# A change to a kernel

A Trainium2 kernel in raw Bass. Each change is traced through the code before it is run; then its result is given, and at the end why.

## The inputs

From the reference program:

~~~python
D_MODEL = 1024
BATCH = 1
SEQ = 256
DEPTH = 2
N_MIXERS = 2
N_META = 16
GRID_W = 64
NA_KH = 8
NA_KW = 16
NA_HEADS = 16
NA_HEAD_DIM = D_MODEL // NA_HEADS
DA_HEADS = 8
DA_HEAD_DIM = D_MODEL // (2 * DA_HEADS)
T5_BUCKETS = 32
T5_MAX_DIST = 128
Q_BLOCK = 128
D_FF = int(math.ceil(8 * D_MODEL / 3 / 128)) * 128
FFN_RES = 0.5
RMS_EPS = 1e-6
N_A_LAYERS = (DEPTH + 1) // 2
N_B_LAYERS = DEPTH // 2
DEPTH_2 = 1
MIX_WIDTH = D_MODEL
ATT_HEADS = 8
ATT_HEAD_DIM = 64
ATT_W = ATT_HEADS * ATT_HEAD_DIM
ROPE_DIM = ATT_HEAD_DIM // 4
ROPE_THETA = 500000.0
MOBA_BLOCK = 256
MOBA_TOPK = 3
Q_BLOCK_2 = 64
MLSTM_HEADS = 4
MLSTM_QK_DIM = 64
MLSTM_V_DIM = 128
ML_QK_W = MLSTM_HEADS * MLSTM_QK_DIM
ML_V_W = MLSTM_HEADS * MLSTM_V_DIM
MLSTM_CHUNK = 64
D_FF_2 = 4 * D_MODEL
EPS = 1e-6
IN_SPLITS = (ATT_W, ATT_W, ATT_W, ML_QK_W, ML_QK_W, ML_V_W, ML_V_W, MLSTM_HEADS, MLSTM_HEADS)
IN_WIDTH = 3 * ATT_W + 2 * ML_QK_W + 2 * ML_V_W + 2 * MLSTM_HEADS
_drawn_inputs = setup_inputs
def setup_inputs(seed=0):
    out = dict(first_inputs(seed))
    for name, value in second_inputs(seed + 1).items():
        if name != "x":
            out[name + "_2"] = value
    return out
def setup_inputs(seed=0):
    import zlib
    import numpy as np
    out = dict(_drawn_inputs(seed))
    spreads = {}
    factors = {'da_subln_g': 3.53,
     'g_mix_pre_2': 3.539,
     'b_igate_2': 64.0,
     'g_mlstm_out_2': 74.02,
     'g_mix_post_2': 16.738,
     'g_mlp_pre_2': 54.027,
     'g_mlp_post_2': 80.216}
    for name, (base, spread) in spreads.items():
        noise = np.random.default_rng([zlib.crc32(name.encode()), seed]).standard_normal(out[name].shape)
        drawn = base * np.exp(spread * noise) if base else spread * noise
        out[name] = __import__('jax').numpy.asarray(drawn.astype(out[name].dtype))
    for name, factor in factors.items():
        out[name] = (out[name] * factor).astype(out[name].dtype)
    return out
~~~

## The kernel

This version passes the check below. Parts that the changes do not touch are left out, as marked.

~~~python
import math
from contextlib import ExitStack
import numpy as np
import concourse.bass as bass
from concourse import mybir
ALU = mybir.AluOpType
ACT = mybir.ActivationFunctionType
AX_X = mybir.AxisListType.X
F32 = mybir.dt.float32
F32R = mybir.dt.float32r
I32 = mybir.dt.int32
P = 128
D = 1024
DC = D // P
NX = 256
NM = 16
NT = NX + NM
FF = 2816
FC = FF // P
FF2 = 4096
EPS = 1e-6
SCALE = 0.125
GRID_W, GRID_H, NA_KH, NA_KW = 64, 4, 8, 16
# ... lines 24 to 28 left out
PANEL_COLS = 256
CW = PANEL_COLS
SLOTS = 4
FFN_PARTS = ((0, 6), (6, 5), (11, 6), (17, 5))
MLP_PARTS = ((0, 8), (8, 8), (16, 8), (24, 8))
FULL = 8
G_NORM = 0
G_NA_BQKV = 96
G_NA_BO = 120
# ... lines 38 to 40 left out
G_MLP_POST = 152
G_MLSTM = 160
G_SUBLN = 164
G_COLS = 165
SUBS = [
    (0, 8, 0.5, NT, NT), (16, 24, 1.0, NT, NT), (32, 40, 0.5, NT, NT),
    (48, 56, 0.5, NT, NT), (64, 72, 1.0, NT, NX), (80, 88, 0.5, NX, NX),
    (G_MIX_PRE, G_MIX_POST, 1.0, NX, NX), (G_MLP_PRE, G_MLP_POST, 1.0, NX, NX),
]
NA, DA, MIX, MLP = 1, 4, 6, 7
# ... lines 51 to 62 left out
        self.p0, self.a0, self.panels, self.groups = panel, group, panels, groups
# ... lines 64 to 73 left out
    for panels, groups in shapes:
# ... lines 75 to 77 left out
PHASES = phases()
# ... lines 79 to 87 left out
    ph = PHASES[phase_index]
# ... lines 89 to 92 left out
def program(nc, A, out):
    with ExitStack() as ctx:
        def sem(name):
            return ctx.enter_context(nc.semaphore(name))
        start = (nc.sbuf_base + 63) // 64 * 64
        cursor = [start]
        def sb(name, shape, dt=F32, at=None):
            cur = cursor if at is None else at
            t = nc.alloc_sbuf_tensor_at(name, shape, dt, offset=cur[0])
            cur[0] += (4 * int(np.prod(shape[1:])) + 63) // 64 * 64
            return t
        w_lo = sb("w_lo", [P, SLOTS, FULL * CW], F32R, [cursor[0]])
        raw = sb("raw", [P, SLOTS, FULL * CW])
        w_hi = sb("w_hi", [P, SLOTS, FULL * CW], F32R)
# ... lines 107 to 111 left out
        y_at = cursor[0]
        y = sb("y", [P, DC, NT])
        z = sb("z", [P, 2, 2, 2, NT])
        z_at = cursor[0] - 8 * NT * 4
        sq_at = cursor[0]
# ... lines 117 to 119 left out
        sd = sb("sd", [P, NT])
        floor = sb("floor", [P, NT])
        gains = sb("gains", [P, G_COLS])
        ident = sb("ident", [P, P])
# ... lines 124 to 127 left out
        row_recip = sb("row_recip", [P, 32])
# ... lines 129 to 132 left out
        stat = sb("stat", [P, 4, 16])
        na_mask = sb("na_mask", [P, GRID_W])
        region = cursor[0]
        bias_at = region + 2 * FC * NT * 4
        end = bias_at + 32 * NT * 4
# ... lines 138 to 142 left out
        mlp_hi = sb("mlp_hi", [P, FF2 // P, NX], F32R, c)
        mlp_lo = sb("mlp_lo", [P, FF2 // P, NX], F32R, c)
# ... lines 145 to 150 left out
        cosined = sb("cosined", [P, DC, NX], F32, c)
        c = [x_hi_at]
        na_probs = sb("na_probs", [P, 16, NT], F32, c)
        c = [sq_at]
        gathered = sb("gathered", [P, 2, 2, P], F32, c)
        c = [x_lo_at]
        da_mix = sb("da_mix", [P, 2, NT], F32, c)
        da_turned = sb("da_turned", [P, 2, 3 * P], F32, c)
# ... lines 159 to 166 stand in the diff
        rpb_in = sb("rpb_in", [16, BAND_ROWS, BAND_W], F32, c)
        meta_in = sb("meta_in", [16, NM], F32, c)
        bands = sb("bands", [16, BANDS], F32, c)
        assert c[0] <= z_at
        c = [end]
        line = sb("line", [8, 2 * NT - 1 - NM], F32, c)
        assert c[0] <= nc.sbuf_usable_end
        c = [region]
        proj = sb("proj", [P, 24, NT], F32, c)
        v_rows = sb("v_rows", [P, 2, D], F32, c)
        v_meta = sb("v_meta", [NM, D], F32, c)
# ... lines 178 to 226 left out
        acc = ctx.enter_context(nc.psum_tensor("acc", [P, 2, 2, 512], F32))
        aux = ctx.enter_context(nc.psum_tensor("aux", [P, 4, 512], F32))
        acc_flat = acc[:, :, :, :].rearrange("p a b n -> p (a b) n")
# ... lines 230 to 236 left out
        w_lo_ready = sem("w_lo_ready")
        panel_used = sem("panel_used")
        acc_free = sem("acc_free")
        x_hi_ready = sem("x_hi_ready")
        x_ready = sem("x_ready")
        h_ready = sem("h_ready")
        half_done = sem("half_done")
        spread_ready = sem("spread_ready")
        h_scaled = sem("h_scaled")
# ... lines 246 to 248 left out
        sd_ready = sem("sd_ready")
# ... lines 250 to 254 left out
        hid_ready = sem("hid_ready")
# ... lines 256 to 271 left out
        lam_full = sem("lam_full")
        lam_step = sem("lam_step")
        lam_exp = sem("lam_exp")
        mix_full = sem("mix_full")
        gate_full = sem("gate_full")
# ... lines 277 to 287 stand in the diff
            mixers[k] = {n: sem(f"{tag}_{n}") for n in (
                "proj", "v_turned", "vm_turned", "v_copied", "v_copied_act", "vm_copied", "scores", "logits", "probs", "turned",
                "turned_copied", "turned_rest", "pv", "evicted", "stats", "weighted", "mixed", "o_step", "o_turned", "sd")}
        meta_scores = sem("meta_scores")
        meta_step = sem("meta_step")
# ... lines 293 to 325 left out
        def rows(w):
            return w.rearrange("(k p) n -> p k n", p=P)
        def source(phase_index, i, j):
            k, second = divmod(phase_index, 2)
            k0, nk = parts_of(phase_index)[j]
            if k in (NA, DA, MIX):
                first = {NA: A["na_w_qkv"][0], DA: A["da_w_qkv"][0], MIX: A["w_in_2"][0]}[k]
                last = {NA: A["na_w_o"][0], DA: A["da_w_o"][0], MIX: A["w_out_2"][0]}[k]
                if second:
                    return rows(last)[:, :, bass.ds(i * 4 * CW + j * CW, CW)]
# ... lines 336 to 342 stand in the diff
                return rows(A["ffn_w_down"][layer, half])[:, k0:k0 + nk, bass.ds(i * CW, CW)]
            w = A["ffn_w_up" if j % 2 else "ffn_w_gate"][layer, half]
            return rows(w)[:, :, bass.ds(i * 2 * CW + (j // 2) * CW, CW)]
        def attention_units(k):
            units = []
            if k == NA:
                for u in range(32):
                        t, hd = u // 2 % 2, u // 4 * 2 + u % 2
                        q = slice(64 * (hd % 2), 64 * (hd % 2) + 64)
                        o = acc_flat[:, 2 * t + hd // 8, 64 * (hd % 8):64 * (hd % 8) + 64]
# ... lines 353 to 365 left out
        def da_unit(u):
            t, hd, half = u // 16, u // 2 % 8, u % 2
# ... lines 368 to 377 left out
        V_SRC = {NA: list(range(16, 24)), DA: list(range(16, 24)), MIX: [8, 9, 10, 11, 16, 17, 18, 19]}
        def wait(eng, s, value):
            if isinstance(value, int) and value <= 0:
                return
            eng.wait_ge(s, value)
        block = ctx.enter_context(nc.Block())
        @block.sync
        def _(sp):
            def load(phase_index, i, j):
                ph = PHASES[phase_index]
                p = i * 4 + (ph.p0 + j)
# ... lines 389 to 395 stand in the diff
            sp.dma_start(gain_rows2[:, :], A["vectors"]).then_inc(in_full, 16)
            sp.dma_start(x_rows[:, :, :], A["x"][0].rearrange("(t p) d -> p t d", p=P)).then_inc(in_full, 16)
            sp.dma_start(meta_rows[:, :], A["meta_tokens"]).then_inc(in_full, 16)
            def tables_out():
                sp.wait_ge(bands_turned, 1)
                sp.dma_start(band_dram, bands[:, :]).then_inc(band_full, 16)
                sp.wait_ge(line_copied, 2)
                sp.dma_start(line_dram, line[:, :]).then_inc(line_full, 16)
# ... lines 404 to 410 left out
            def da_bias_in(hd):
                sp.dma_start(da_bias[:, hd, :, NM:NT],
                             bass.AP(line_dram.tensor, hd * reach, [[1, P], [P, 2], [1, NX]])).then_inc(da_bias_full, 16)
# ... lines 414 to 416 left out
            def value_blocks_in():
                sp.wait_ge(blocks_zeroed, 1)
                sp.wait_ge(mixers[NA]["vm_copied"], 1)
# ... lines 420 to 423 left out
            def between(n, panel):
# ... lines 425 to 427 left out
                if n == 5:
                    if panel == 0:
                        sp.wait_ge(line_full, 16)
                        sp.wait_ge(h_ready, DC * (NA + 2))
                    if panel < 8:
                        da_bias_in(panel)
                if n == 11 and panel == 0:
                    sp.wait_ge(h_ready, DC * (DA + 2))
                    for dst, src in ((causal[:, :], A["causal"]), (causal_t[:, :], A["causal_t"]),
                                     (rotate[:, :], A["rotate"]), (pick[:, :], A["pick"]), (freq[:, :], A["freq"]),
                                     (pos_i[:, :], A["positions_2"][0].partition_broadcast(P)),
                                     (tail[:, :, :], rows(A["w_in_2"][0])[:, :, 3072:3080])):
                        sp.dma_start(dst, src).then_inc(mix_full, 16)
# ... lines 441 to 446 stand in the diff
                    for i in range(2, 5):
                        for j in range(4):
                            load(n, i, j)
                            if i > 2:
                                diagonals_in(4 * i + j - 12)
                        if i == 2:
                            tables_out()
                            sp.wait_ge(band_full, 16)
                            for t in range(2):
                                sp.dma_start(na_bias[:, :, t, 0:NM],
                                             band_dram[:, BANDS - NM:BANDS].partition_broadcast(P)).then_inc(mask_full, 16)
                    first = 5
                if n in (1, 5, 11):
                    for panel in range(ph.panels):
                        load(n, panel // 4, panel % 4)
                        between(n, panel)
                elif bodies - first > 1:
                    with sp.Fori(first, bodies) as i:
                        for j in range(4):
                            load(n, i, j)
                elif bodies > first:
                    for j in range(4):
                        load(n, first, j)
                for j in range(ph.panels % 4):
# ... lines 471 to 482 stand in the diff
        @block.tensor
        def _(pe):
            def product(o, wh, wl, xh, xl, first, last):
                nc.tensor.matmul(o, wh, xh, start=first, stop=False)
                nc.tensor.matmul(o, wh, xl, start=False, stop=False)
                return nc.tensor.matmul(o, wl, xh, start=False, stop=last)
            def chunk(o, slot, q, xh, xl, k, first, last):
                for m in range(2):
                    w = slice(q * CW + m * P, q * CW + m * P + P)
                    mm = product(o[:, m, :], w_hi[:, slot, w], w_lo[:, slot, w], xh[:, k, :], xl[:, k, :], first, last)
                return mm
            def panel(n, i, j, free, o, chunks, first, last, rhs_hi, rhs_lo, wait_rhs, halfway=None, at=4, inside=None):
                p = i * 4 + (PHASES[n].p0 + j)
                pe.wait_ge(w_lo_ready, p + 1)
                if free is not None:
                    wait(pe, acc_free, free)
                for q, k in enumerate(chunks):
# ... lines 500 to 504 left out
                    mm = chunk(o[:, :, 0:rhs_hi.shape[2]], (PHASES[n].p0 + j) % SLOTS, q, rhs_hi, rhs_lo, k,
                               first and q == 0, last and q == len(chunks) - 1)
                mm.then_inc(panel_used, 1)
            def last_panel(k_, free, chunks, only, rhs_hi, rhs_lo):
# ... lines 509 to 514 left out
                for m in range(2):
                    for q, k in enumerate(chunks):
# ... lines 517 to 519 left out
                        mm = product(acc[:, 1, m, 0:tokens], w_hi[:, p % SLOTS, w], w_lo[:, p % SLOTS, w], rhs_hi[:, k, :],
# ... lines 521 to 523 left out
            def first_panels(k_, tokens):
                n = 2 * k_
                ph = PHASES[n]
                for k in range(DC):
# ... lines 528 to 538 left out
                    for j in range(2):
                        for m in range(2):
                            w = slice(k * CW + m * P, k * CW + m * P + P)
                            mm = nc.tensor.matmul(banks(n, 0, j)[:, m, 0:tokens], w_hi[:, (ph.p0 + j) % SLOTS, w],
# ... lines 543 to 579 left out
            def from_heads(k_, tokens):
# ... lines 581 to 586 left out
                last_panel(k_, ph.a0 + 2, range(8), True, x_hi[:, :, 0:tokens], x_lo[:, :, 0:tokens])
            def down(k_, units_before, rhs_hi, rhs_lo, parts, chunks_per_unit):
                n = 2 * k_ + 1
                ph = PHASES[n]
                def ready(k):
                    if k % chunks_per_unit == 0:
                        pe.wait_ge(hid_ready, units_before + k // chunks_per_unit + 1)
                for g in range(4):
                    for j, (k0, nk) in enumerate(parts):
                        if (g, j) == (3, 3):
                            last_panel(k_, None, range(k0, k0 + nk), False, rhs_hi, rhs_lo)
# ... lines 598 to 603 stand in the diff
                for half in range(2):
                    mm = nc.tensor.matmul(ps_sum[:, 0:tokens], ones[:, :], sq_sum[:, half, 0:tokens],
                                          start=half == 0, stop=half == 1)
                mm.then_inc(sum_ready, 1)
            def sum_most(k_, tokens):
                pe.wait_ge(sq_added, additions(2 * k_ + 1) + 3)
                pe.wait_ge(sd_ready, 2 * k_ + 1)
# ... lines 611 to 623 left out
            def turn_values(k, b):
# ... lines 625 to 631 left out
                for c in (2 * b, 2 * b + 1):
# ... lines 633 to 641 left out
                    for t in range(2):
                        tr = nc.tensor.transpose(aux[:, b, NX * (c % 2) + P * t:NX * (c % 2) + P * t + P],
                                                 proj[:, src, P * t:P * t + P], ident[:, :])
                tr.then_inc(s["v_turned"], 1)
                if b == 3 and k != MIX:
                    pe.wait_ge(s["v_copied"], 2)
                    for c, src in enumerate(V_SRC[k]):
                        tr = nc.tensor.transpose(aux[0:NM, c // 4, P * (c % 4):P * (c % 4) + P],
                                                 proj[:, src, NX:NT], ident[:, :])
                    tr.then_inc(s["vm_turned"], 1)
            def attention(k, between=None):
# ... lines 653 to 655 left out
                for step in range(n + 2):
# ... lines 657 to 666 left out
                    if step < n:
                        u = step
                        q, kk, w, bias, v0, vw, nb, rest, o = units[u]
# ... lines 670 to 874 left out
            for k in range(8):
# ... lines 876 to 878 left out
                if k == NA:
                    s = mixers[NA]
                    def meta_part(step):
                        if step == 2:
                            for hd in range(16):
                                q = slice(64 * (hd % 2), 64 * (hd % 2) + 64)
                                mm = nc.tensor.matmul(
# ... lines 886 to 888 left out
                        if step == 6:
                            pe.wait_ge(meta_step, 5)
                            for g in range(2):
                                tr = nc.tensor.transpose(acc_flat[:, 3, NM * g:NM * g + NM], meta_probs[:, 8 * g:8 * g + 8, :],
                                                         ident[0:NM, 0:NM])
                            tr.then_inc(meta_turn, 1)
                        if step == 8:
                            pe.wait_ge(meta_copied, 1)
                            pe.wait_ge(blocks_full, 16 * 16)
                            for g in range(2):
                                mm = nc.tensor.matmul(acc_flat[0:NM, 1 + 2 * g, :], meta_turned[:, g, :], v_blocks[:, g, :],
# ... lines 900 to 908 left out
                if k == MIX:
# ... lines 910 to 916 left out
                    for t in range(2):
                        nc.tensor.transpose(cols[:, 4 * t:4 * t + 4], gate[6][:, P * t:P * t + P], ident[0:4, 0:4])
                        tr = nc.tensor.transpose(cols[:, 8 + 4 * t:12 + 4 * t], gate[10][:, P * t:P * t + P], ident[0:4, 0:4])
                    tr.then_inc(cols_turned, 1)
                    pe.wait_ge(s["v_copied_act"], 2)
                    for step in range(5):
                        if step < 4:
                            hd = step
                            wait(pe, ml_w, hd - 1)
# ... lines 926 to 938 left out
                        if step >= 1:
                            hd = step - 1
                            pe.wait_ge(ml_w, hd + 1)
                            o = acc_flat[:, hd, :]
# ... lines 943 to 945 left out
                                             start=True, stop=False)
                            nc.tensor.matmul(o[:, NX:NX + P + 1], wt[:, hd % 2, NX:3 * P], v_ml[:, 1, hd, 0:P + 1],
                                             start=False, stop=True).then_inc(ml_pv, 1)
                    attention(k, rope_part)
                    turn_heads(k, False)
# ... lines 951 to 970 stand in the diff
                if isinstance(i, int):
                    n, local = next_panel(n, i * 4 + j)
                    i, j = divmod(local, 4)
                ph = PHASES[n]
                slot = (ph.p0 + j) % SLOTS
                size = parts_of(n)[j % 4][1] * CW // pieces
                w = slice(piece * size, piece * size + size)
                if piece == 0:
                    act.wait_ge(raw_full[slot], (i + ((ph.p0 + j) // 4 + 1)) * 16)
                ins = nc.scalar.activation(w_hi[:, slot, w], raw[:, slot, w], ACT.Copy)
                if piece == pieces - 1:
                    ins.then_inc(w_hi_ready, 1)
            def square(event, pair, src, tokens, bias=None):
                if pair == 0:
                    wait(act, sum_ready, event)
# ... lines 986 to 990 left out
                if bias is None:
                    nc.scalar.activation(dst, src, ACT.Square).then_inc(sq_ready, 1)
                else:
                    nc.scalar.activation(dst[:, 0, :], src[:, 0, :], ACT.Square, bias=bias[0])
                    nc.scalar.activation(dst[:, 1, :], src[:, 1, :], ACT.Square, bias=bias[1]).then_inc(sq_ready, 1)
            def square_half(k, m):
# ... lines 997 to 1003 left out
                bias = gains[:, G_NA_BO + 6 + m:G_NA_BO + 7 + m] if k == NA else 0.0
# ... lines 1005 to 1010 left out
            def deviation(k, tokens):
                act.wait_ge(sum_ready, 2 * k + 2)
                act.wait_ge(rstd_ready, 2 * k + 1)
                nc.scalar.activation(sd[:, 0:tokens], ps_post[:, 0:tokens], ACT.Sqrt, bias=eps[:, 0:1], scale=1.0 / D)\
                    .then_inc(sd_ready, 1)
                if k < MLP:
                    nc.scalar.activation(floor[:, 0:tokens], ps_post[:, 0:tokens], ACT.Identity, bias=eps[:, 1:2],
                                         scale=EPS / D).then_inc(floor_ready, 1)
            def deviation_in(k, tokens):
                if k == 0:
                    act.wait_ge(sum_ready, 1)
                    nc.scalar.activation(floor[:, 0:tokens], ps_sum[:, 0:tokens], ACT.Sqrt, bias=eps[:, 0:1], scale=1.0 / D)\
                        .then_inc(sd_ready, 1)
                else:
                    act.wait_ge(variance_ready, k)
                    nc.scalar.activation(floor[:, 0:tokens], floor[:, 0:tokens], ACT.Sqrt).then_inc(sd_ready, 1)
            def high_part(k, c):
                g0, _, _, tokens, _ = SUBS[k]
                act.wait_ge(h_ready, DC * k + c + 1)
                nc.scalar.activation(x_hi[:, c, 0:tokens], h[:, c, 0:tokens], ACT.Copy,
                                     scale=gains[:, g0 + c:g0 + c + 1]).then_inc(x_hi_ready, 1)
            def split_first(behind):
                tokens = SUBS[0][3]
                for c in range(DC):
                    high_part(0, c)
                behind()
                for pair in range(4):
                    square(0, pair, h[:, 2 * pair:2 * pair + 2, 0:tokens], tokens)
            def boundary(k):
                tokens = SUBS[k][4]
# ... lines 1041 to 1048 stand in the diff
                    if c % 2:
                        high(n, 0, 2, c // 2, 4)
                        square(n, c // 2, h[:, c - 1:c + 1, 0:tokens], tokens)
                high(n, 0, 3)
                deviation_in(k + 1, tokens)
                if k + 1 not in (NA, DA, MIX, MLP):
                    load_table(ACT.Silu)
            def bodies(n, step):
                ph = PHASES[n]
                total = ph.panels // 4
                loop_to = total if n % 2 == 0 and n // 2 not in (NA, DA, MIX) else 1
# ... lines 1060 to 1068 left out
                for j in range(ph.panels % 4):
                    step(total, j)
            def output_steps(n, k):
                tokens = SUBS[k][4]
                groups_of = PHASES[n].panels // PHASES[n].groups
                last = PHASES[n].panels - 1
                def step(i, j):
# ... lines 1076 to 1082 stand in the diff
                        square(2 * k + 1, g, acc[:, g % 2, :, 0:tokens], tokens, bias)
                    if local <= last - 2:
                        high(n, i, j + 2)
# ... lines 1086 to 1092 stand in the diff
                s = mixers[k]
                units = attention_units(k)
                n = len(units)
                for u in range(n + 1):
                    if between is not None:
                        between(u)
                    if u < n:
                        w = units[u][2]
                        act.wait_ge(s["logits"], u + 1)
                        wait(act, s["turned"], u - 1)
                        nc.scalar.activation(probs[:, u % 2, 0:w], logits[:, u % 2, 0:w], ACT.Exp, scale=-1.0,
                                             bias=neg_max[:, u:u + 1], accum_out=row_sums[:, u:u + 1])\
                            .then_inc(s["probs"], 1)
                    if u >= 1 and units[u - 1][7]:
                        v = u - 1
                        act.wait_ge(s["turned_copied"], v + 1)
                        wait(act, s["pv"], v - 1)
                        nc.scalar.activation(turned[0:NM, v % 2, 2 * P:3 * P], aux[0:NM, 2 + v % 2, 2 * P:3 * P],
                                             ACT.Copy).then_inc(s["turned_rest"], 1)
            def na_attention(between):
                s = mixers[NA]
                for u in range(4, 32):
                    between(u)
                    if u == 4:
                        act.wait_ge(panel_used, PHASES[2 * NA].p0 + 12)
                    na_exp(u)
            def na_exp(u):
# ... lines 1120 to 1123 left out
                    nc.scalar.activation(na_prob(u), logits[:, u % 2, :], ACT.Exp, scale=-1.0,
                                         bias=neg_max[:, u:u + 1], accum_out=row_sums[:, u:u + 1]).then_inc(s["probs"], 1)
            def da_exp(step):
                s = mixers[DA]
                for u in (2 * step, 2 * step + 1):
# ... lines 1129 to 1131 left out
                    nc.scalar.activation(da_probs[:, u % 4, :], logits[:, u % 2, :], ACT.Exp, scale=-1.0,
                                         bias=neg_max[:, u:u + 1], accum_out=row_sums[:, u:u + 1])\
                        .then_inc(s["probs"], 1)
            def da_attention():
                s = mixers[DA]
                def evict(idx):
# ... lines 1138 to 1140 left out
                    squares = sq[:, :, :, :].rearrange("p a b n -> p (a b n)")
# ... lines 1142 to 1213 left out
            for k in range(8):
# ... lines 1215 to 1217 left out
                if k in (NA, DA, MIX):
                    s = mixers[k]
                    def step(i, j):
# ... lines 1221 to 1234 left out
                        if k == NA:
                            a = i * 4 + (ph.a0 + j)
                            act.wait_ge(acc_free, a + 1)
                            for m in range(2):
                                col = (2 - i) * 8 + 2 * j + m
                                ins = nc.scalar.activation(
                                    proj[:, col, :], z[:, j % 2, 0, m, :], ACT.Identity,
                                    bias=gains[:, G_NA_BQKV + col:G_NA_BQKV + col + 1])
# ... lines 1243 to 1256 left out
                    if k == DA:
                        da_attention()
                        nc.scalar.activation(stat[:, 1, :], stat[:, 0, :], ACT.Sqrt, bias=eps[:, 0:1],
                                             scale=1.0 / P).then_inc(s["sd"], 1)
                        for c in range(8):
                            act.wait_ge(s["o_turned"], c + 1)
                            nc.scalar.activation(x_hi[:, c, 0:NX], aux[:, c % 4, 0:NX], ACT.Copy,
                                                 scale=gains[:, G_SUBLN:G_SUBLN + 1]).then_inc(x_hi_ready, 1)
                    if k == MIX:
                        for hd in range(4):
# ... lines 1267 to 1269 left out
                            nc.scalar.activation(ex[:, hd % 2, 0:NX], ex[:, hd % 2, 0:NX], ACT.Exp,
                                                 bias=r_col[:, 0, hd:hd + 1])
                            nc.scalar.activation(ex[:, hd % 2, NX:3 * P], ex[:, hd % 2, NX:3 * P], ACT.Exp,
                                                 bias=r_col[:, 1, hd:hd + 1]).then_inc(ml_exp, 1)
                        attention(k)
                        act.wait_ge(ml_norm, 5)
                        nc.scalar.activation(stat[:, 1, 0:8], stat[:, 0, 0:8], ACT.Sqrt, bias=eps[:, 0:1],
                                             scale=1.0 / P).then_inc(s["sd"], 1)
                        high(n, 2, 5)
                        for c in range(8):
# ... lines 1280 to 1285 left out
                            nc.scalar.activation(x_hi[:, c, 0:NX], src, ACT.Copy).then_inc(x_hi_ready, 1)
# ... lines 1287 to 1296 left out
                else:
                    before = ffns.index(k) * FC // 2
                    def step(i, j):
                        split(n, i, j)
                        a, u, unit = i * 4 + (ph.a0 + j), j // 2, i * 2 + (before + j // 2)
                        if j % 2 == 0:
                            act.wait_ge(acc_free, a + 1)
                            nc.scalar.activation(z[:, u, 0, :, 0:tokens], z[:, u, 0, :, 0:tokens], ACT.Silu)\
                                .then_inc(silu_ready, 1)
                        else:
                            act.wait_ge(hidf_ready, unit + 1)
                            nc.scalar.activation(hid_hi[:, bass.ds(i * 4 + (j // 2) * 2, 2), 0:tokens],
                                                 z[:, u, 1, :, 0:tokens], ACT.Copy).then_inc(hid_hi_ready, 1)
# ... lines 1310 to 1322 stand in the diff
                if isinstance(i, int):
                    n, local = next_panel(n, i * 4 + j)
                    i, j = divmod(local, 4)
                ph = PHASES[n]
                slot = (ph.p0 + j) % SLOTS
                w = slice(0, parts_of(n)[j % 4][1] * CW)
                dve.wait_ge(w_hi_ready, i * 4 + (ph.p0 + j + 1))
                nc.vector.tensor_tensor(w_lo[:, slot, w], raw[:, slot, w], w_hi[:, slot, w].bitcast(F32), ALU.subtract)\
                    .then_inc(w_lo_ready, 1)
            def reciprocal(k, tokens):
                dve.wait_ge(sd_ready, 2 * k + 1)
                nc.vector.reciprocal(rstd[:, 0, 0:tokens], floor[:, 0:tokens]).then_inc(rstd_ready, 1)
                dve.wait_ge(rstd_ready, max(2 * k, 1))
            def low_part(k, c):
                g0, _, _, tokens, _ = SUBS[k]
                dve.wait_ge(x_hi_ready, SPLIT_IN[k] + c + 1)
                nc.vector.scalar_tensor_tensor(
                    out=x_lo[:, c, 0:tokens], in0=h[:, c, 0:tokens], scalar=gains[:, g0 + c:g0 + c + 1],
                    in1=x_hi[:, c, 0:tokens].bitcast(F32), op0=ALU.mult, op1=ALU.subtract).then_inc(x_ready, 1)
            def add_squares(event, pair, tokens):
                dve.wait_ge(sq_ready, squares_before(event) + pair + 1)
                wait(dve, sq_added, additions(event) + pair - 1)
                nc.vector.tensor_tensor(sq_sum[:, :, 0:tokens], sq_sum[:, :, 0:tokens], sq[:, pair % 2, :, 0:tokens],
                                        ALU.add).then_inc(sq_added, 1)
# ... lines 1347 to 1352 left out
            def scale_h(k, c0, c1):
                tokens = SUBS[k][4]
                s = sd[:, 0:tokens].unsqueeze(1).broadcast_to([P, c1 - c0, tokens])
                nc.vector.tensor_tensor(h[:, c0:c1, 0:tokens], h[:, c0:c1, 0:tokens], s, ALU.mult).then_inc(scaled_ready, c1 - c0)
            def add_y(k, c0, c1):
                tokens = SUBS[k][4]
                dve.wait_ge(scaled_ready, DC * k + c1)
                nc.vector.tensor_tensor(h[:, c0:c1, 0:tokens], h[:, c0:c1, 0:tokens], y[:, c0:c1, 0:tokens], ALU.add)\
                    .then_inc(h_ready, c1 - c0)
            def residual(k):
                tokens = SUBS[k][4]
                for m in range(2):
                    dve.wait_ge(sq_ready, squares_before(2 * k + 1) + 4 + m)
                    ins = scaled_y(k, 6 + m, acc[:, 1, m, 0:tokens], tokens)
                ins.then_inc(acc_free, 1)
                dve.wait_ge(sd_ready, 2 * k + 2)
                scale_h(k, 0, 1)
                add_y(k, 0, 1)
                scale_h(k, 1, 2)
                add_y(k, 1, 2)
                if k < MLP:
                    low_part(k + 1, 0)
                for q in range(1, 4):
# ... lines 1376 to 1384 stand in the diff
                    if k < MLP:
                        low_part(k + 1, 2 * q - 1)
                if k == MLP:
                    return
                low_part(k + 1, 6)
                low_part(k + 1, 7)
                low(2 * k + 2, 0, 2)
                for pair in range(1, 4):
                    add_squares(2 * k + 2, pair, SUBS[k + 1][3])
                low(2 * k + 2, 0, 3)
            def variance(k, tokens):
                dve.wait_ge(sum_ready, 2 * k + 1)
                dve.wait_ge(floor_ready, k)
                nc.vector.scalar_tensor_tensor(out=floor[:, 0:tokens], in0=ps_sum[:, 0:tokens], scalar=1.0 / D,
                                               in1=floor[:, 0:tokens], op0=ALU.mult, op1=ALU.add).then_inc(variance_ready, 1)
            def unscale_h(k, part):
                tokens = SUBS[k][3]
                if part == 0:
                    nc.vector.reciprocal(rstd[:, 1, 0:tokens], sd[:, 0:tokens]).then_inc(rstd_ready, 1)
# ... lines 1404 to 1409 left out
                nc.vector.tensor_tensor(h[:, c, 0:tokens], h[:, c, 0:tokens], spread(1, tokens), ALU.mult)\
                    .then_inc(h_scaled, 1)
# ... lines 1412 to 1428 left out
            def evacuate(n, i, j, tokens, dst, p, factor=None):
                dve.wait_ge(panel_used, p + 1)
# ... lines 1431 to 1436 left out
                ins.then_inc(acc_free, 1)
            def bodies(n, step):
# ... lines 1439 to 1450 left out
                for j in range(ph.panels % 4):
                    step(total, j)
            def output_steps(n, k):
                ph = PHASES[n]
                tokens = SUBS[k][4]
                groups_of = ph.panels // ph.groups
# ... lines 1457 to 1463 stand in the diff
                            ins = scaled_y(k, 2 * g + m, acc[:, g % 2, m, 0:tokens], tokens)
                        ins.then_inc(acc_free, 1)
                    if local <= last - 2:
                        low(n, i, j + 2)
                    if local == last - 2 and k < MLP:
                        low(n, i, j + 3)
                        low(n, i, j + 4)
                    if k == 0 and local in (4, 6, 9, 11):
# ... lines 1472 to 1478 stand in the diff
                dve.wait_ge(bias_full[g], 16 * 16)
                dve.wait_ge(mask_full, 16 * 3)
                for hd in range(4 * g, 4 * g + 4):
                    b = na_bias[:, hd, :, NM:NT].rearrange("p t (y x) -> p t y x", y=4)
                    nc.vector.tensor_tensor(b, b, na_mask[:, :].unsqueeze(1).unsqueeze(1).broadcast_to([P, 2, 4, GRID_W]),
                                            ALU.add).then_inc(masked, 2)
# ... lines 1485 to 1490 left out
            def attention(k, between=None):
# ... lines 1492 to 1494 left out
                for u in range(n + 1):
                    if between is not None:
                        between(u)
                    if u < n:
                        q, kk, w, bias, v0, vw, nb, rest, o = units[u]
                        dve.wait_ge(s["scores"], u + 1)
                        wait(dve, s["probs"], u - 1)
# ... lines 1502 to 1519 left out
            def da_logits(u):
                s = mixers[DA]
                q, kk, bias = da_unit(u)
# ... lines 1523 to 1723 left out
            for k in range(8):
# ... lines 1725 to 1909 left out
                elif k == MLP:
                    def step(i, j):
# ... lines 1912 to 1917 left out
                        dve.wait_ge(acc_free, a + 1)
                        zz = z[:, j % 2, 0, :, 0:NX]
                        nc.vector.scalar_tensor_tensor(out=z[:, j % 2, 1, :, 0:NX], in0=zz, scalar=0.0, in1=zz,
                                                       op0=ALU.max, op1=ALU.mult).then_inc(hidf_ready, 1)
                        dve.wait_ge(hid_hi_ready, u + 1)
                        dst = bass.ds(i * 8 + 2 * j, 2)
                        nc.vector.tensor_tensor(mlp_lo[:, dst, :], z[:, j % 2, 1, :, 0:NX], mlp_hi[:, dst, :].bitcast(F32),
                                                ALU.subtract).then_inc(hid_ready, 1)
                    bodies(n, step)
                else:
                    before = ffns.index(k) * FC // 2
                    def step(i, j):
# ... lines 1930 to 1935 left out
                        if j % 2:
                            dve.wait_ge(silu_ready, unit + 1)
                            dve.wait_ge(acc_free, a + 1)
                            up = z[:, u, 1, :, 0:tokens]
                            nc.vector.tensor_tensor(up, up, z[:, u, 0, :, 0:tokens], ALU.mult).then_inc(hidf_ready, 1)
                            dve.wait_ge(hid_hi_ready, unit + 1)
                            dst = bass.ds(i * 4 + (j // 2) * 2, 2)
                            nc.vector.tensor_tensor(hid_lo[:, dst, 0:tokens], up, hid_hi[:, dst, 0:tokens].bitcast(F32),
                                                    ALU.subtract).then_inc(hid_ready, 1)
                    bodies(n, step)
# ... lines 1946 to 1955 stand in the diff
                for pair in range(1, 3):
                    pool.wait_ge(sq_ready, squares_before(event) + pair + 1)
                    wait(pool, sq_added, additions(event) + pair - 1)
                    nc.gpsimd.tensor_tensor(sq_sum[:, :, 0:tokens], sq_sum[:, :, 0:tokens],
                                            sq[:, pair % 2, :, 0:tokens], ALU.add).then_inc(sq_added, 1)
                pool.wait_ge(sq_added, additions(event) + 2)
                nc.gpsimd.tensor_tensor(sq_sum[:, 0, 0:tokens], sq_sum[:, 0, 0:tokens], sq_sum[:, 1, 0:tokens],
                                        ALU.add).then_inc(sq_added, 1)
            for k in range(8):
# ... lines 1965 to 1973 left out
                if k == MIX:
# ... lines 1975 to 1983 left out
                                            ALU.subtract).then_inc(tail_step, 1)
                    pool.wait_ge(rope_sin, 2)
                    pool.wait_ge(acc_free, PHASES[2 * k].a0 + 12)
                    for m in range(4):
# ... lines 1988 to 1994 stand in the diff
    nf = np.maximum(n, 1).astype(np.float32)
    large = 8 + (np.log(nf / np.float32(8)) / np.float32(math.log(16)) * np.float32(8)).astype(np.int32)
    large = np.minimum(large, 15)
    return np.where(rel > 0, 16, 0) + np.where(n < 8, n, large)
def shape_constants():
# ... lines 2000 to 2002 left out
    first = np.clip(col - NA_KW // 2, 0, GRID_W - NA_KW)
    inside = (col[None, :] >= first[:, None]) & (col[None, :] < first[:, None] + NA_KW)
# ... lines 2005 to 2028 left out
def kernel(**inputs):
# ... lines 2030 to 2035 left out
    A = {name: nc.dram_tensor(f"in_{name}", a.shape, mybir.dt.from_np(a.dtype), kind="ExternalInput").ap()
# ... lines 2037 to 2041 left out
~~~

## The check

Each version is built for the chip and then run in the instruction-level simulator with its race detector on. The run must end, and the outputs must be finite and agree with the reference within bounds. A version can fail by a data race, a semaphore race, a deadlock, NaN or inf, wrong values, a read of memory that it has not written, or a refusal by the build. The simulator fills memory that was never written with NaN and refuses most reads of bytes that still belong to an earlier tile. The race detector takes semaphore waits and drains, with what follows from them, as order. Queue order serves between TensorE's matmuls and transposes, except in the row-tile case below; on another engine it does not order a compute instruction's write after an earlier compute instruction's read, whatever the distance. It also counts as data races, when nothing orders them, two engines on one PSUM bank and 32-partition quadrant, reads included; two matmuls from different row tiles of one tiling mode into one bank and quadrant; and two Pool instructions in which different Q7 cores both read or both write the same 16 partitions, the cores being counted from each operand's start partition. A wait on an engine's compute instruction covers its earlier compute instructions. Most reads of SBUF or PSUM bytes last written under another tensor's name are refused, padding included.

## Change 1, to the kernel above

~~~diff
--- before.py
+++ after.py
@@ -159,8 +159,15 @@
         c = [z_at + 2 * NT * 4]
         da_probs = sb("da_probs", [P, 4, NT], F32, c)
         assert c[0] <= z_at + 8 * NT * 4
-        c = [region]
+        c = [region + 2 * (FF2 // P) * NX * 4]
         out_rows = sb("out_rows", [P, 2, D], F32, c)
+        scaled_rows = sb("scaled_rows", [P, 2, D], F32, c)
+        assert c[0] <= end
+        c = [y_at]
+        gain_wide = sb("gain_wide", [P, D], F32, c)
+        assert c[0] <= z_at
+        c = [sq_at]
+        squares = sb("squares", [P, 512], F32, c)
         c = [y_at]
         onehot = sb("onehot", [32, 2 * NT - 1 - NM], F32, c)
         table = sb("table", [32, 8], F32, c)
@@ -277,11 +284,15 @@
         table_loaded = sem("table_loaded")
         floor_ready = sem("floor_ready")
         variance_ready = sem("variance_ready")
-        sd_turned = sem("sd_turned")
-        rows_ready = sem("rows_ready")
         out_turned = sem("out_turned")
         out_copied = sem("out_copied")
-        out_copied_dve = sem("out_copied_dve")
+        gain_full = sem("gain_full")
+        quarter_done = sem("quarter_done")
+        quarter_square = sem("quarter_square")
+        quarter_scaled = sem("quarter_scaled")
+        row_bias = sem("row_bias")
+        row_sd = sem("row_sd")
+        row_rstd = sem("row_rstd")
         out_full = sem("out_full")
         mixers = {}
         for k, tag in ((NA, "na"), (DA, "da"), (MIX, "mix")):
@@ -336,7 +347,7 @@
                 return rows(first)[:, :, bass.ds(i * -1024 + (2048 + j * CW), CW)]
             if k == MLP:
                 if second:
-                    return rows(A["w_down_2"][0])[:, k0:k0 + nk, bass.ds(i * CW, CW)]
+                    return rows(A["w_down_2"][0])[:, bass.ds(i * 8 + 2 * j, 2), :]
                 return rows(A["w_up_2"][0])[:, :, bass.ds(i * 4 * CW + j * CW, CW)]
             layer, half = divmod([0, 2, 3, 5].index(k), 2)
             if second:
@@ -389,7 +400,8 @@
                 slot = (ph.p0 + j) % SLOTS
                 nk = parts_of(phase_index)[j][1]
                 wait(sp, panel_used, p - 3)
-                sp.dma_start(raw[:, slot, 0:nk * CW].rearrange("p (k n) -> p k n", n=CW),
+                width = D if phase_index == 2 * MLP + 1 else CW
+                sp.dma_start(raw[:, slot, 0:nk * CW].rearrange("p (k n) -> p k n", n=width),
                              source(phase_index, i, j)).then_inc(raw_full[slot], 16)
             sp.dma_start(ident[:, :], A["ident"]).then_inc(in_full, 16)
             sp.dma_start(gain_rows[:, :], A["norm_g"].rearrange("l j (c p) -> (l j c) p", p=P)).then_inc(in_full, 16)
@@ -441,6 +453,10 @@
             for n, ph in enumerate(PHASES):
                 bodies = ph.panels // 4
                 first = 0
+                if n == 2 * MLP + 1:
+                    sp.wait_ge(h_ready, DC * (MIX + 2))
+                    sp.dma_start(gain_wide[:, :], A["vectors"][G_MLP_POST - 96:G_MLP_POST - 96 + DC, :]
+                                 .rearrange("c p -> (c p)").partition_broadcast(P)).then_inc(gain_full, 16)
                 if n == 0:
                     for j in range(8):
                         load(n, j // 4, j % 4)
@@ -471,12 +487,9 @@
                     load(n, bodies, j)
                 if n == 2 * NA + 1:
                     value_blocks_in()
-            for b in range(2):
-                for t in range(2):
-                    if t == 1 and b == 1:
-                        sp.wait_ge(out_copied_dve, 1)
-                    else:
-                        sp.wait_ge(out_copied, 2 * b + t + 1)
+            for t in range(2):
+                for b in range(2):
+                    sp.wait_ge(out_copied, 2 * t + b + 1)
                     sp.dma_start(out[0, P * t:P * t + P, 512 * b:512 * b + 512], out_rows[:, t, 512 * b:512 * b + 512])\
                         .then_inc(out_full, 16)
             sp.wait_ge(out_full, 64)
@@ -598,6 +611,41 @@
                         else:
                             panel(n, g, j, ph.a0 + g - 1 if j == 0 else None, acc[:, g % 2, :, :], range(k0, k0 + nk), j == 0,
                                   j == 3, rhs_hi, rhs_lo, ready if g == 0 else lambda k: None)
+            def row_products(slot, kk, k, t, b, first, last):
+                o = aux[:, 2 * t + b, :]
+                w = slice(D * kk + 512 * b, D * kk + 512 * b + 512)
+                tok = slice(P * t, P * t + P)
+                nc.tensor.matmul(o, mlp_hi[:, k, tok], w_hi[:, slot, w], start=first, stop=False)
+                nc.tensor.matmul(o, mlp_hi[:, k, tok], w_lo[:, slot, w], start=False, stop=False)
+                return nc.tensor.matmul(o, mlp_lo[:, k, tok], w_hi[:, slot, w], start=False, stop=last)
+            def rows_of_h(t):
+                for c in range(DC):
+                    tr = nc.tensor.transpose(acc_flat[:, 2 * t + c // 4, P * (c % 4):P * (c % 4) + P],
+                                             h[:, c, P * t:P * t + P], ident[:, :])
+                tr.then_inc(out_turned, 1)
+            def down_rows(units_before):
+                ph = PHASES[2 * MLP + 1]
+                for p in range(ph.panels):
+                    slot = (ph.p0 + p) % SLOTS
+                    last = p == ph.panels - 1
+                    pe.wait_ge(w_lo_ready, ph.p0 + p + 1)
+                    pe.wait_ge(hid_ready, units_before + p + 1)
+                    if last:
+                        pe.wait_ge(acc_free, ph.a0)
+                        pe.wait_ge(h_scaled, 4 * MLP)
+                        rows_of_h(0)
+                        for t in range(2):
+                            for b in range(2):
+                                for kk in range(2):
+                                    mm = row_products(slot, kk, 2 * p + kk, t, b, False, kk == 1)
+                                mm.then_inc(quarter_done, 1)
+                    else:
+                        for kk in range(2):
+                            for t in range(2):
+                                for b in range(2):
+                                    mm = row_products(slot, kk, 2 * p + kk, t, b, p == 0 and kk == 0, False)
+                        mm.then_inc(panel_used, 1)
+                rows_of_h(1)
             def sum_all(k_, tokens):
                 pe.wait_ge(sq_added, additions(2 * k_) + 3)
                 wait(pe, sd_ready, 2 * k_)
@@ -951,20 +999,9 @@
                 if k in (NA, DA, MIX):
                     from_heads(k, tokens_out)
                 elif k == MLP:
-                    down(k, 4 * FC // 2, mlp_hi[:, :, :], mlp_lo[:, :, :], MLP_PARTS, 2)
+                    down_rows(4 * FC // 2)
                 else:
                     down(k, ffns.index(k) * FC // 2, hid_hi[:, :, 0:tokens], hid_lo[:, :, 0:tokens], FFN_PARTS, 2)
-            pe.wait_ge(sd_ready, 16)
-            for t in range(2):
-                tr = nc.tensor.transpose(aux[:, 1, P * t:P * t + P], sd[:, P * t:P * t + P], ident[:, :])
-            tr.then_inc(sd_turned, 1)
-            for c in range(8):
-                pe.wait_ge(h_ready, DC * 8 + c + 1)
-                for t in range(2):
-                    tr = nc.tensor.transpose(acc[:, t, c // 4, P * (c % 4):P * (c % 4) + P], h[:, c, P * t:P * t + P],
-                                             ident[:, :])
-                    if c % 4 == 3:
-                        tr.then_inc(out_turned, 1)
         @block.scalar
         def _(act):
             def high(n, i, j, piece=0, pieces=1):
@@ -1041,8 +1078,6 @@
                 square_half(k, 0)
                 square_half(k, 1)
                 deviation(k, tokens)
-                if k == MLP:
-                    return
                 n = 2 * k + 2
                 for c in range(DC):
                     high_part(k + 1, c)
@@ -1076,7 +1111,7 @@
                     local = 4 * i + j
                     if local == 1:
                         load_table(ACT.Sqrt)
-                    if (local + 1) % groups_of == 0 and local < last:
+                    if (local + 1) % groups_of == 0 and local < last and k < MLP:
                         g = local // groups_of
                         act.wait_ge(panel_used, PHASES[n].p0 + local + 1)
                         bias = [gains[:, b:b + 1] for b in range(G_NA_BO + 2 * g, G_NA_BO + 2 * g + 2)] if k == NA else None
@@ -1086,7 +1121,7 @@
                     if local == last - 2 and k < MLP:
                         high(n, i, j + 3)
                         high(n, i, j + 4)
-                    if local == last:
+                    if local == last and k < MLP:
                         boundary(k)
                 bodies(n, step)
             def attention(k, between=None):
@@ -1310,13 +1345,16 @@
                     bodies(n, step)
                 output_steps(n + 1, k)
             for t in range(2):
-                act.wait_ge(out_turned, t + 1)
-                act.wait_ge(rows_ready, 1)
-                nc.scalar.activation(out_rows[:, t, 0:512], acc[:, t, 0, :], ACT.Copy, scale=row_recip[:, t:t + 1])\
-                    .then_inc(out_copied, 1)
-            act.wait_ge(out_turned, 3)
-            nc.scalar.activation(out_rows[:, 0, 512:D], acc[:, 0, 1, :], ACT.Copy, scale=row_recip[:, 0:1])\
-                .then_inc(out_copied, 1)
+                for b in range(2):
+                    q = 2 * t + b
+                    act.wait_ge(quarter_done, q + 1)
+                    wait(act, quarter_square, q)
+                    nc.scalar.activation(squares[:, :], aux[:, q, :], ACT.Square, accum_out=stat[:, 0, q:q + 1])\
+                        .then_inc(quarter_square, 1)
+                act.wait_ge(quarter_square, 2 * t + 2)
+                act.wait_ge(row_bias, t + 1)
+                nc.scalar.activation(stat[:, 2, t:t + 1], stat[:, 0, 2 * t + 1:2 * t + 2], ACT.Sqrt,
+                                     bias=stat[:, 1, t:t + 1], scale=1.0 / D).then_inc(row_sd, 1)
         @block.vector
         def _(dve):
             def low(n, i, j):
@@ -1376,9 +1414,6 @@
                     scale_h(k, 2 * q, 2 * q + 2)
                     if k < MLP and q > 1:
                         low_part(k + 1, 2 * q - 2)
-                    if k == MLP and q == 1:
-                        dve.wait_ge(sd_turned, 1)
-                        nc.vector.reciprocal(row_recip[:, 0:2], aux[:, 1, 0:2 * P:P]).then_inc(rows_ready, 1)
                     if q == 3:
                         dve.wait_ge(acc_free, PHASES[2 * k + 1].a0 + 4)
                     add_y(k, 2 * q, 2 * q + 2)
@@ -1457,7 +1492,7 @@
                 last = ph.panels - 1
                 def step(i, j):
                     local = 4 * i + j
-                    if (local + 1) % groups_of == 0 and local < last:
+                    if (local + 1) % groups_of == 0 and local < last and k < MLP:
                         g = local // groups_of
                         dve.wait_ge(sq_ready, squares_before(2 * k + 1) + g + 1)
                         for m in range(2):
@@ -1472,7 +1507,7 @@
                         mask_bias((4, 6, 9, 11).index(local))
                     if k > 0 and k not in (NA, DA, MIX) and 4 <= local < 9:
                         unscale_h(k, local - 4)
-                    if local == last:
+                    if local == last and k < MLP:
                         residual(k)
                 bodies(n, step)
             def mask_bias(g):
@@ -1946,10 +1981,27 @@
                 if k == 0:
                     dve.wait_ge(line_full, 16)
                 output_steps(n + 1, k)
-            dve.wait_ge(out_turned, 4)
-            dve.wait_ge(rows_ready, 1)
-            nc.vector.tensor_scalar(out_rows[:, 1, 512:D], acc[:, 1, 1, :], row_recip[:, 1:2], None, ALU.mult)\
-                .then_inc(out_copied_dve, 1)
+            dve.wait_ge(gain_full, 16)
+            for t in range(2):
+                for b in range(2):
+                    q = 2 * t + b
+                    half = slice(512 * b, 512 * b + 512)
+                    if b == 1:
+                        nc.vector.tensor_scalar(stat[:, 1, t:t + 1], stat[:, 0, 2 * t:2 * t + 1], 1.0 / D, EPS,
+                                                ALU.mult, ALU.add).then_inc(row_bias, 1)
+                    dve.wait_ge(quarter_square, q + 1)
+                    nc.vector.tensor_tensor(scaled_rows[:, t, half], aux[:, q, :], gain_wide[:, half], ALU.mult)\
+                        .then_inc(quarter_scaled, 1)
+                dve.wait_ge(row_sd, t + 1)
+                nc.vector.reciprocal(stat[:, 3, t:t + 1], stat[:, 2, t:t + 1]).then_inc(row_rstd, 1)
+                dve.wait_ge(row_rstd, t + 1)
+                dve.wait_ge(out_turned, t + 1)
+                dve.wait_ge(quarter_scaled, 2 * t + 2)
+                for b in range(2):
+                    half = slice(512 * b, 512 * b + 512)
+                    nc.vector.scalar_tensor_tensor(out=out_rows[:, t, half], in0=scaled_rows[:, t, half],
+                                                   scalar=stat[:, 3, t:t + 1], in1=acc_flat[:, 2 * t + b, :],
+                                                   op0=ALU.mult, op1=ALU.add).then_inc(out_copied, 1)
         @block.gpsimd
         def _(pool):
             def add_squares(event, tokens):
@@ -1988,7 +2040,8 @@
                         for c in (m, 4 + m):
                             nc.gpsimd.tensor_tensor(cosined[:, c, :], proj[:, c, 0:NX], cosine[:, :], ALU.mult)\
                                 .then_inc(rope_cos, 1)
-                add_squares(2 * k + 1, SUBS[k][4])
+                if k < MLP:
+                    add_squares(2 * k + 1, SUBS[k][4])
 def t5_buckets():
     rel = np.arange(-(NT - 1), NX)
     n = np.abs(rel)
~~~

### Trace

1. Hunks in order.
 - SBUF map: `out_rows` moves to region+65536; adds `scaled_rows` there, `gain_wide` at `y_at`, `squares` at `sq_at`.
 - Semaphores: three removed, seven added.
 - `source`/`load`: a phase-15 panel becomes two whole 1024-wide rows blocks.
 - SP: `gain_wide` DMA before the phase-15 loads; output stores reordered.
 - PE: `down_rows` accumulates in the four banks of `aux`; `rows_of_h` fills `acc`; old tail removed.
 - ACT: squares and `boundary` dropped for MLP; new tail with squares and square root.
 - DVE: `residual` dropped for MLP; new tail. Pool: squares sum dropped for MLP.

2. SBUF sizes. `mlp_hi` and `mlp_lo` take 32·256·4 = 32768 bytes each, so region+65536 follows them if they start at region (their start line is left out). `out_rows` and `scaled_rows` take 8192 each, ending at region+81920. `end` is region + 47872 + 34816 = region+82688, so the assert holds. `gain_wide` is 4096 bytes inside y's 8704. `squares` is 2048 bytes where `sq` stood. The local `squares` in `da_attention` shadows the new name only inside that function.

3. Weight panels. `MLP_PARTS` gives nk=8, so `nk*CW` = 2048 = 2 x 1024, and the rearrange with n=1024 gives [P, 2, 1024], matching `bass.ds(i * 8 + 2 * j, 2)`. Panel 0 is chunks 0,1; panel 7 (i=1, j=3) is 14,15; panel 15 is 30,31. `row_products` uses `D * kk + 512 * b`, at most 1536..2048. The chunk is `2 * p + kk`, equal. `high` and `low` split the full 2048 columns, unchanged.

4. Does PE read hidden chunks that are ready? The up-phase writes `bass.ds(i * 8 + 2 * j, 2)` per unit, then increments `hid_ready`. PE waits 44+p+1, with `units_before` 4·22//2 = 44: p=0 waits 45, p=15 waits 60. DVE waited for `hid_hi_ready` before that subtraction, so both `mlp_hi` and `mlp_lo` are covered.

5. Matmul form. Stationary `mlp_hi[:, k, tok]` is [128, 128], moving weights are [128, 512], output [tokens, 512] fp32, exactly one bank. The Trainium skill's PSUM page says a `first_mm` clears has_written bits over its bank and quadrants; can four open groups clear each other? `aux[:, 2*t+b]` gives each its own bank, `start` only at p=0, kk=0. The transposes of `rows_of_h(0)` in the middle go to `acc`. The groups survive.

6. Is `aux` free at p=0? Earlier readers include `ps_sum` and `ps_post` (definitions left out) and the MIX copies. `variance(7)` reads `ps_sum` before DVE evacuates phase 14; `deviation(6)` on ACT ends in `floor_ready`, which DVE waits for in `variance(7)`. PE's wait for `hid_ready` 45 is on a later DVE instruction. Should some first panels occupy `aux`, the later phase-14 panels wait through `acc_free` for their in-order evacuations. `sum_most` is not called in `down_rows`, so nothing printed puts a sum into `aux` during the phase.

7. Slot recycling. SP waits `panel_used` p-3 before refilling a slot. PE increments for p=0..14 and not for 15. The last load, panel 15, needs only ph.p0+12, reached after panel 11. ACT produces panels 2..15 by `local <= last - 2`, DVE likewise; the waits removed between these panels concerned only squares and evacuation. No wait beyond the last increment remains in printed lines.

8. `rows_of_h`. `acc_free` ≥ `ph.a0` means all phase-14 groups are evacuated: the old code used `ph.a0 + g - 1` with g=0 as the double-buffered value, one fewer. `h_scaled` ≥ 4·7 = 28: does the count get there? `unscale_h` runs with parts 0..4; part 0 makes the reciprocal, parts 1..4 each end in one `h_scaled` increment over a slice `c` whose definition is left out. Sublayers 1..7 at four each give 28. For MLP the call at local 4..8 is retained, before the DVE tail, and it needs nothing from PE's last panel. No cycle.

9. Is that h the right summand? The old result was (h·sd + y)/sd with unscaled h, so h + y/sd. The new result is `aux`·gain·(1/sd) + transposed h. The post factor in `SUBS` for MLP is 1.0. The gain rows are G_MLP_POST-96 = 56..63 of `vectors`, with 96 the column of `G_NA_BQKV`; G_COLS 165 leaves 69 such rows, consistent. Nothing printed rescales those gain columns.

10. `gain_wide` timing. SP waits `h_ready` ≥ 8·8 = 64. Initial 8 plus seven residuals of 8 gives 64, so the last `add_y(6)` has read y. No MLP code now writes y, since `scaled_y` is skipped at k=7. The DMA stands after all phase-14 loads, and 64 arrives earlier without it. DVE waits `gain_full` 16 before reading.

11. ACT tail. `quarter_done` q+1 follows the eighth chunk-half product of each bank: in the last panel each quarter runs kk=0,1 and stops. ACT squares bank q while PE writes bank q+1: different banks. `squares` is rewritten after `wait(act, quarter_square, q)`. Old `sq` reads ended before, since PE's `sum_all(7)` waited for `sq_added` additions(14)+3 and `quarter_done` is later on PE. `load_table(ACT.Sqrt)` at local 1 remains.

12. Statistics. For t=0: `stat[:,0,0]` and `[0,1]` are sums. DVE at b=1 reads column 0, after having waited `quarter_square` 1 at b=0; it increments `row_bias` to 1. ACT waits `quarter_square` 2 and `row_bias` 1, and takes sqrt(sum1/D + sum0/D + EPS). Could this cross-wait lock? DVE issues `row_bias` before its wait for quarter 2, so no. For t=1 the values are 3, 4 and 2, in other columns. ACT of quarter 2 does not touch columns DVE reads then.

13. DVE tail. It reads bank q only after ACT's square of q, so no ACT/DVE bank overlap on `aux`. `scaled_rows` is reread after `quarter_scaled` 2t+2, `stat[:,3,t]` after `row_rstd` t+1, and `acc_flat` banks 2t, 2t+1 after `out_turned` t+1. PE's `rows_of_h(1)` writes banks 2,3 while DVE may read 0,1. The multiply and the final op each have one PSUM input, within the PSUM page's rule.

14. Stores. `out_copied` comes from DVE only, values 1..4 in (t, b) order, matching SP's 2t+b+1. `out_full` reaches 64. Old `sd_turned`, `rows_ready` and `out_copied_dve` have no printed user left. Pool's skipped `add_squares` at event 15 matches the absent squares and the absent `sd_ready` consumers.

15. Weighing. Every changed access closes on a printed wait. The riskiest is the last panel's `rows_of_h(0)`, reading h after in-place unscaling and overwriting `acc`; `pe.wait_ge(h_scaled, 4 * MLP)` and `pe.wait_ge(acc_free, ph.a0)` close it. Residual doubt rests on left-out definitions of the `aux` names and the start of `mlp_hi`. The forecast is a pass.

Verdict before the run: it passes the check (chance of passing: 82 in 100).

### Result

The version passed the check.

## Why change 1 passed

A near version failed with a data race:

~~~text
PsumBankConflict: PSUM bank conflict (core 0): Activation READ(aux) and the earlier DVE READ(aux) both use PSUM bank 4, partitions 0-31, and nothing orders them: the earlier instruction is DVE instruction #1210 and engine Activation is only synchronized with DVE instructions through #1209.
Prior Instruction I-13513 : DVE TensorTensor wait:S[quarter_done]>=1 out=[dt.float32@scaled_rows_90_set:[[2048, 128], [1, 512]]] in=[dt.float32@aux_set:[[2048, 128], [1, 512]], dt.float32@gain_wide_91_set:[[1024, 128], [1, 512]]] op=AluOpType.mult  update:S[quarter_scaled]++1
[cut]
~~~

From that version to this one:

~~~diff
--- before.py
+++ after.py
@@ -1987,9 +1987,8 @@
                     q = 2 * t + b
                     half = slice(512 * b, 512 * b + 512)
-                    dve.wait_ge(quarter_done, q + 1)
                     if b == 1:
-                        dve.wait_ge(quarter_square, 2 * t + 1)
                         nc.vector.tensor_scalar(stat[:, 1, t:t + 1], stat[:, 0, 2 * t:2 * t + 1], 1.0 / D, EPS,
                                                 ALU.mult, ALU.add).then_inc(row_bias, 1)
+                    dve.wait_ge(quarter_square, q + 1)
                     nc.vector.tensor_tensor(scaled_rows[:, t, half], aux[:, q, :], gain_wide[:, half], ALU.mult)\
                         .then_inc(quarter_scaled, 1)
~~~

The easiest place to break is each bank of `aux` in the tail, because two engines read it: ACT squares `aux[:, q, :]` and DVE multiplies the same bank by `gain_wide`. Both reads depend on PE's `quarter_done`, and that alone sets no order between the two readers. The PSUM page of the Trainium skill states that two engines on one bank and quadrant collide, reads against reads included.

In this version the line `dve.wait_ge(quarter_square, q + 1)` stands directly before the multiply. ACT raises `quarter_square` with the square of bank q, so DVE reads the bank only after ACT has finished with it.

The near version waited on `quarter_done` there instead, and took `quarter_square` at `2 * t + 1` only when b == 1. Its message names an Activation read of `aux` in bank 4 against DVE's TensorTensor with `wait:S[quarter_done]>=1`, which is q = 0: both engines could start once PE finished that quarter.

The moved wait also still covers the statistic. At b = 1 the `tensor_scalar` reads `stat[:, 0, 2 * t]` after the b = 0 wait for 2t+1, so dropping the old explicit wait loses nothing. DVE issues `row_bias` before its wait for 2t+2, so ACT's square root cannot lock against it.

On a chip. No chip run of this version is shown, and a pass in the simulator leaves that open.

The trace in hindsight. The forecast was right. Step 13 decided it: DVE reads bank q only after ACT's square of q, exactly the order the near version lacked; step 12 supplied the matching check that the statistic is covered and the cross-wait cannot lock. Step 11 miscounts: `quarter_done` follows the 32nd chunk product of each bank (16 panels of two chunks), which is the second in the last panel, not the eighth; the order drawn from it still holds. Steps 6 and 8 rested on left-out lines: the definitions of `ps_sum` and `ps_post`, and the slice `c` in `unscale_h`. Step 2 assumed where `mlp_hi` starts. The pass settles these doubts for the simulator only.

To carry over. When a tail makes two engines read the same PSUM bank, check that one reader waits for the other's completion; a shared wait on the producer does not order the two reads.
